# A change to a kernel

A Trainium2 kernel in Tile. Each change is traced through the code before it is run; then its result is given, and at the end why.

## The inputs

From the reference program:

~~~python
D_MODEL = 1024
BATCH = 1
SEQ = 1024
DEPTH = 1
DEC_BATCH = 8
DEC_SEQ = 1
PAST_LEN = 512
PAGE_SIZE = 128
HEAD_DIM = 64
N_HEADS_A = (D_MODEL // 2) // HEAD_DIM
D_A = N_HEADS_A * HEAD_DIM
D_B = D_MODEL // 4
D_C = D_MODEL // 4
D_MIX = D_A + D_B + D_C
D_IN = 3 * D_A + 2 * D_B + D_C
DILATED = ((128, 1), (512, 4), (2048, 16))
WINDOW_MAX = 2048
BLK = 128
CONV_WIDTH = 31
POOL_WINDOWS = (2, 4, 8, 16)
POOL_GROUP = D_C // len(POOL_WINDOWS)
POOL_PREFIX = max(POOL_WINDOWS) - 1
NUM_BUCKETS = 32
MAX_EXACT = NUM_BUCKETS // 2
REL_MAX_DIST = WINDOW_MAX
D_FF = ((8 * D_MODEL // 3 + 255) // 256) * 256
EPS = 1e-6
NEG_INF = -1e30
kernel_name = 'hybrid_dilated_conv_pool_decoder_step'
_drawn_inputs = setup_inputs
def setup_inputs(seed: int = 0) -> dict:
    key = jax.random.key(seed)
    ks = jax.random.split(key, 32)
    f32 = jnp.float32
    def nrm(k, shape, scale):
        return jax.random.normal(k, shape, f32) * scale
    w_buf = min(WINDOW_MAX, PAST_LEN)
    return {
        'x_prompt': nrm(ks[0], (BATCH, SEQ, D_MODEL), 1.0),
        'x_sample': nrm(ks[1], (DEC_BATCH, DEC_SEQ, D_MODEL), 1.0),
        'cache_attn_k': nrm(ks[2], (DEPTH, DEC_BATCH, w_buf, N_HEADS_A, HEAD_DIM), 1.0),
        'cache_attn_v': nrm(ks[3], (DEPTH, DEC_BATCH, w_buf, N_HEADS_A, HEAD_DIM), 1.0),
        'cache_conv': nrm(ks[4], (DEPTH, DEC_BATCH, CONV_WIDTH - 1, D_B), 0.5),
        'cache_pool': nrm(ks[5], (DEPTH, DEC_BATCH, POOL_PREFIX, D_C), 1.0),
        'rel_bias': nrm(ks[6], (NUM_BUCKETS, N_HEADS_A), 0.5),
        'g_ffn1': 1.0 + nrm(ks[7], (DEPTH, D_MODEL), 0.05),
        'w_ffn1_gu': nrm(ks[8], (DEPTH, D_MODEL, 2 * D_FF), D_MODEL ** -0.5),
        'w_ffn1_down': nrm(ks[9], (DEPTH, D_FF, D_MODEL), D_FF ** -0.5),
        'g_mix': 1.0 + nrm(ks[10], (DEPTH, D_MODEL), 0.05),
        'w_in': nrm(ks[11], (DEPTH, D_MODEL, D_IN), D_MODEL ** -0.5),
        'g_q': 1.0 + nrm(ks[12], (DEPTH, HEAD_DIM), 0.05),
        'g_k': 1.0 + nrm(ks[13], (DEPTH, HEAD_DIM), 0.05),
        'conv_w': nrm(ks[14], (DEPTH, CONV_WIDTH, D_B), CONV_WIDTH ** -0.5),
        'conv_b': nrm(ks[15], (DEPTH, D_B), 0.02),
        'conv_ln_g': 1.0 + nrm(ks[16], (DEPTH, D_B), 0.05),
        'conv_ln_b': nrm(ks[17], (DEPTH, D_B), 0.02),
        'conv_pw': nrm(ks[18], (DEPTH, D_B, D_B), D_B ** -0.5),
        'pool_w': nrm(ks[19], (DEPTH, len(POOL_WINDOWS), POOL_GROUP, POOL_GROUP), POOL_GROUP ** -0.5),
        'pool_scale': 1.0 + nrm(ks[20], (DEPTH, D_C), 0.1),
        'w_out': nrm(ks[21], (DEPTH, D_MIX, D_MODEL), D_MIX ** -0.5),
        'g_ffn2': 1.0 + nrm(ks[22], (DEPTH, D_MODEL), 0.05),
        'w_ffn2_gu': nrm(ks[23], (DEPTH, D_MODEL, 2 * D_FF), D_MODEL ** -0.5),
        'w_ffn2_down': nrm(ks[24], (DEPTH, D_FF, D_MODEL), D_FF ** -0.5),
    }
def setup_inputs(seed=0):
    import zlib
    import numpy as np
    out = dict(_drawn_inputs(seed))
    spreads = {}
    factors = {'g_q': 8.0, 'conv_b': 5.749, 'conv_ln_g': 3.266, 'conv_ln_b': 8.0, 'g_ffn2': 3.114}
    for name, (base, spread) in spreads.items():
        noise = np.random.default_rng([zlib.crc32(name.encode()), seed]).standard_normal(out[name].shape)
        drawn = base * np.exp(spread * noise) if base else spread * noise
        out[name] = __import__('jax').numpy.asarray(drawn.astype(out[name].dtype))
    for name, factor in factors.items():
        out[name] = (out[name] * factor).astype(out[name].dtype)
    return out
~~~

## The kernel

This version passes the check below. Parts that the changes do not touch are left out, as marked.

~~~python
import math
import numpy as np
import concourse.bass as bass
import concourse.tile as tile
from concourse import mybir
F32 = mybir.dt.float32
F32R = mybir.dt.float32r
AF = mybir.ActivationFunctionType
ALU = mybir.AluOpType
PSUM = bass.MemoryType.PSUM
DRAM = bass.MemoryType.DRAM
P = 128
D = 1024
KT = D // P
SEQ = 1024
NS = 8
T = SEQ + NS
CW = T // 3
CH = [slice(i * CW, (i + 1) * CW) for i in range(3)]
FF = 2816
NF = FF // P
PAST = 512
EPS = 1e-6
NEG = -1e30
NEAR = list(range(PAST - 128, PAST))
FAR = list(range(0, PAST - 128, 4))
# ... lines 27 to 32 stand in the diff
                  / np.float32(math.log(128)) * np.float32(16)).astype(np.int32)
    return np.where(d < 16, d, np.minimum(large, 31))
def _count(d):
    return ((d >= 0) & (d <= 128)) * 1 + ((d >= 0) & (d <= 512) & (d % 4 == 0)) + ((d >= 0) & (d % 16 == 0))
def _rows(d):
    d = np.asarray(d)
    m = np.zeros((33, d.size), np.float32)
    c = _count(d)
    ok = d >= 0
    m[_bucket(np.maximum(d, 0))[ok], np.arange(d.size)[ok]] = 1.0
    m[32] = np.where(c > 0, np.log(np.maximum(c, 1)), NEG).astype(np.float32)
    return m
def _constants():
    out = {}
    e = np.zeros((P, 3, P), np.float32)
    e[:, 0] = np.eye(P)
    e[:, 1] = 1.0 / D
# ... lines 50 to 71 stand in the diff
            w = WINDOWS[2 * t + q]
            pc[q * 64:(q + 1) * 64, t, 0] = 1.0 / w
            pc[q * 64:(q + 1) * 64, t, 1:] = w / np.minimum(w, np.arange(16) + 1.0)
    out["c_pool"] = pc
    return out
VEC = {}
def _layout(i):
    a = {k: np.asarray(v) for k, v in i.items()}
    o = _constants()
    x = np.concatenate([a["x_prompt"][0], a["x_sample"][:, 0]], axis=0).T
    o["x"] = x.reshape(KT, P, 3, CW).transpose(2, 1, 0, 3)
    for n in "12":
        w = a[f"w_ffn{n}_gu"][0].reshape(KT, P, 2, NF, P)
        o[f"wgu{n}"] = w.transpose(3, 2, 1, 0, 4).reshape(NF, 2, P, D)
        o[f"wdn{n}"] = a[f"w_ffn{n}_down"][0].reshape(NF, P, D)
    w = a["w_in"][0]
    o["win"] = w.reshape(KT, P, 18, P).transpose(2, 1, 0, 3).reshape(18, P, D)
    o["wv"] = w[:, 1024:1536].reshape(2, 4, P, 2, 256).transpose(3, 0, 2, 1, 4).reshape(2, 2, P, D)
    o["wout"] = a["w_out"][0].reshape(KT, P, 8, P).transpose(2, 1, 0, 3).reshape(8, P, D)
    pw = a["conv_pw"][0].reshape(2, P, 256).transpose(1, 0, 2).reshape(P, 512)
    pl = np.zeros((P, 2, P), np.float32)
    for g in range(4):
        q = g % 2
        pl[q * 64:(q + 1) * 64, g // 2, q * 64:(q + 1) * 64] = a["pool_w"][0, g]
    o["wsm"] = np.concatenate([pw, pl.reshape(P, 256)], axis=1)
    cols = []
    VEC.clear()
    def put(name, m):
        VEC[name] = sum(c.shape[1] for c in cols)
        cols.append(m)
    put("g1", a["g_ffn1"][0].reshape(KT, P).T)
    put("gm", a["g_mix"][0].reshape(KT, P).T)
    put("g2", a["g_ffn2"][0].reshape(KT, P).T)
    put("gq", np.tile(a["g_q"][0], 2)[:, None])
    put("gk", np.tile(a["g_k"][0], 2)[:, None])
    put("cw", a["conv_w"][0].reshape(31, 2, P).transpose(2, 1, 0).reshape(P, 62))
    put("cb", a["conv_b"][0].reshape(2, P).T)
    put("lg", a["conv_ln_g"][0].reshape(2, P).T)
    put("lb", a["conv_ln_b"][0].reshape(2, P).T)
# ... lines 111 to 118 stand in the diff
    cv = cv.reshape(8, PAST, 512)
    o["cv"] = cv[:, keys]
    o["cconv"] = a["cache_conv"][0].transpose(2, 0, 1).reshape(2, P, 8, 30)
    o["cpool"] = a["cache_pool"][0].transpose(2, 0, 1).reshape(2, P, 8, 15)
    return {k: np.ascontiguousarray(v) for k, v in o.items()}
OUTS = {
    "yT": (D, T), "kT": (512, T), "vN": (T, 512),
    "convp": (256, 30), "convs": (256, 8, 30), "poolp": (256, 15), "pools": (256, 8, 15),
}
class Trunk:
    def __init__(self, tc, io):
        self.tc, self.nc, self.io = tc, tc.nc, io
# ... lines 131 to 140 stand in the diff
            self.body()
    def pg(self, name, dt=F32):
        return self.pgs.tile([P, PG], dt, tag="pg", name=name)
    def t(self, name, w=CW, dt=F32):
        return self.tmp.tile([P, w], dt, tag="t", name=name)
    def ps(self):
        return self.psp.tile([P, 512], F32, tag="ps", name="ps")
    def s2(self):
        return self.s2p.tile([P, 1024], F32, tag="s2", name="s2")
    def hi(self, out, src):
        self.nc.scalar.activation(out, src, AF.Copy)
    def lo(self, out, src, hi, eng=None):
        (eng or self.nc.vector).tensor_tensor(out, src, hi.bitcast(F32), op=ALU.subtract)
    def unit(self, src, eng=None, n=D):
        nc = self.nc
        raw = self.wrp.tile([P, D], F32, tag="wr", name="wr")
        nc.sync.dma_start(raw[:, :n], src)
        hi = self.whp.tile([P, D], F32R, tag="wh", name="whi")
        lo = self.whp.tile([P, D], F32R, tag="wh", name="wlo")
        self.hi(hi[:, :n], raw[:, :n])
        self.lo(lo[:, :n], raw[:, :n], hi[:, :n], eng)
        return hi, lo
    def mm3(self, out, pairs):
        mm = self.nc.tensor.matmul
        n = len(pairs)
        for i, (wh, wl, xh, xl) in enumerate(pairs):
            mm(out, wh, xh, start=i == 0, stop=False)
            mm(out, wh, xl, start=False, stop=False)
            mm(out, wl, xh, start=False, stop=i == n - 1)
# ... lines 170 to 207 stand in the diff
        gu_w, dn_w, hm = {}, {}, {}
        def load_gu(f):
            if f < NF:
                gu_w[f] = [self.unit(wgu[f, s]) for s in range(2)]
        def gu(f):
            w = gu_w.pop(f)
            mh, ml = self.pg("mh", F32R), self.pg("ml", F32R)
            for c in range(3):
                pg, pu = self.ps(), self.ps()
# ... lines 217 to 224 stand in the diff
        def down(gi):
            fs = [2 * gi, 2 * gi + 1]
            order = [(d, c) for d in range(KT) for c in range(3)]
            if gi == G - 1:
                order = [(d, c) for c in range(3) for d in range(KT)]
            for d, c in order:
                ps = self.s2()[:, :CW]
                col = slice(d * P, (d + 1) * P)
# ... lines 233 to 238 stand in the diff
            gu(2 * gi)
            load_gu(2 * gi + 2)
            if gi:
                down(gi - 1)
# ... lines 243 to 248 stand in the diff
        self.h = h = [self.pg(f"h{k}") for k in range(KT)]
        self.mat = cst.tile([P, 3, P], F32, name="mat")
# ... lines 251 to 256 stand in the diff
        for c in range(3):
            for k in range(KT):
# ... lines 259 to 269 stand in the diff
        self.mix = self.mixer()
        h = [self.pg(f"h{k}") for k in range(KT)]
        for k in range(KT):
            nc.scalar.dma_start(h[k][:, :T], hd[k])
        mh, ml = self.mix
        for d in range(KT):
            hi, lo = self.unit(io["wout"][d])
            for c in range(3):
                ps = self.ps()[:, :CW]
                self.mm3(ps, [(hi[:, k * P:(k + 1) * P], lo[:, k * P:(k + 1) * P], mh[k][:, CH[c]], ml[k][:, CH[c]])
                              for k in range(KT)])
# ... lines 281 to 303 stand in the diff
        nc.scalar.dma_start(onehot2[0:33, 0:128], io["c_rel"][:, 1024:1152])
        rows = self.pg("rows")
        rows2 = self.t("rows2")
        for i in range(2):
            ps = self.ps()
            nc.tensor.matmul(ps[0:8, :], rel[:, 0:8], onehot[0:33, i * 512:(i + 1) * 512], start=True, stop=True)
            nc.vector.tensor_copy(rows[0:8, i * 512:(i + 1) * 512], ps[0:8, :])
        ps = self.ps()
        nc.tensor.matmul(ps[0:8, 0:128], rel[:, 0:8], onehot2[0:33, 0:128], start=True, stop=True)
        nc.vector.tensor_copy(rows2[0:8, 0:128], ps[0:8, 0:128])
        rd = self.dr.tile([8, 1152], F32, name="rd")
        nc.scalar.dma_start(rd[:, 0:1024], rows[0:8, 0:1024])
        nc.scalar.dma_start(rd[:, 1024:1152], rows2[0:8, 0:128])
        zd = []
        for i in range(8):
            z = self.dr.tile([P, 1168], F32, name=f"zd{i}")
            nc.scalar.dma_start(bass.AP(z.tensor, z.offset, [[1153, P], [1, 1151]]),
                                bass.AP(rd.tensor, rd.offset + i * 1152, [[0, P], [1, 1151]]))
# ... lines 322 to 331 stand in the diff
            x = self.pg(f"cx{t}")
            nc.gpsimd.memset(x[:, 0:16], 0.0)
            w = self.unit(win[16 + t], nc.gpsimd)
# ... lines 335 to 341 stand in the diff
            cx.append(x)
        for t in range(2):
            g = self.pg(f"glu{t}")
            nc.gpsimd.memset(g[:, 0:30], 0.0)
            wg = self.unit(win[14 + t], nc.gpsimd)
            wv = self.unit(win[12 + t], nc.gpsimd)
            for c in range(3):
                pg, pv = self.ps()[:, :CW], self.ps()[:, :CW]
# ... lines 350 to 356 stand in the diff
            nc.scalar.dma_start(io["convs"][t * P:(t + 1) * P], ext[t][0][:, :, 1:31])
# ... lines 358 to 365 stand in the diff
            x = self.pg(f"qk{t}")
# ... lines 367 to 375 stand in the diff
                next(conv, None)
                next(conv, None)
# ... lines 378 to 387 stand in the diff
            for i in range(9):
                tok = slice(i * P, (i + 1) * P) if i < 8 else slice(T - P, T)
                ps = self.ps()[:, 0:256]
                mm = nc.tensor.matmul
                for k in range(KT):
                    s = slice((k % 4) * 256, (k % 4 + 1) * 256)
                    wh, wl = ws[k // 4]
                    mm(ps, self.xh[k][:, tok], wh[:, s], start=k == 0, stop=False)
# ... lines 396 to 404 stand in the diff
        for i in range(8):
            nc.scalar.dma_start(io["vN"][i * P:(i + 1) * P], vt[i // 2][:, i % 2, :])
        nc.scalar.dma_start(io["vN"][SEQ:T], vs[120:128])
# ... lines 408 to 419 stand in the diff
        mh, ml = [], []
        self.attention(qk, vt, zd, smp, mh, ml)
        for x in late:
            xh, xl = self.pg("mixh", F32R), self.pg("mixl", F32R)
            for c in range(3):
                self.hi(xh[:, CH[c]], x[:, CH[c]])
                self.lo(xl[:, CH[c]], x[:, CH[c]], xh[:, CH[c]], nc.gpsimd)
            mh.append(xh)
            ml.append(xl)
        return mh, ml
    def pool_windows(self, t, x, pe, poolc):
        nc = self.nc
        g = nc.gpsimd
        n = 16 + SEQ
        s = [x]
        cur = x
        for w in (1, 2, 4, 8)[:2 + 2 * t]:
            nxt = self.pg("win")
            g.memset(nxt[:, 0:16], 0.0)
            g.tensor_tensor(nxt[:, 16:n], cur[:, 16:n], cur[:, 16 - w:n - w], op=ALU.add)
            s.append(nxt)
            cur = nxt
        out = self.pg("pooled")
        for q in range(2):
            w = WINDOWS[2 * t + q]
            src = s[2 * t + q + 1]
            sl = slice(q * 64, (q + 1) * 64)
            nc.vector.tensor_tensor(src[sl, 16:32], src[sl, 16:32], poolc[sl, t, 1:17], op=ALU.mult)
            nc.vector.scalar_tensor_tensor(out[sl, 0:SEQ], src[sl, 16:n], poolc[sl, t, 0:1], x[sl, 16:n],
                                           op0=ALU.mult, op1=ALU.subtract)
            red = self.t("red")
            nc.vector.tensor_reduce(red[sl, 0:8], pe[sl, :, 16 - w:16], op=ALU.add, axis=mybir.AxisListType.X)
            nc.vector.scalar_tensor_tensor(out[sl, SEQ:T], red[sl, 0:8], poolc[sl, t, 0:1], pe[sl, :, 15],
                                           op0=ALU.mult, op1=ALU.subtract)
        return out
    def conv_taps(self, glu, ext):
        nc = self.nc
        self.cy = []
        for t in range(2):
            y = self.pg(f"cy{t}")
            self.cy.append(y)
            prod = self.t("cprod")
            cw = VEC["cw"] + 31 * t
            pv = prod[:, 0:248].rearrange("p (b j) -> p b j", j=31)
            nc.gpsimd.tensor_tensor(pv, ext[t], self.vec[:, cw:cw + 31].unsqueeze(1).to_broadcast([P, 8, 31]),
                                    op=ALU.mult)
            red = self.t("cred")
            nc.vector.tensor_reduce(red[:, 0:8], pv, op=ALU.add, axis=mybir.AxisListType.X)
            nc.vector.tensor_scalar(y[:, SEQ:T], red[:, 0:8], self.v("cb", t), None, op0=ALU.add)
            for j in range(31):
                src = glu[t][:, j:j + SEQ]
                if j == 0:
                    nc.vector.tensor_scalar(y[:, 0:SEQ], src, self.v("cw", 31 * t), self.v("cb", t),
                                            op0=ALU.mult, op1=ALU.add)
                else:
                    nc.vector.scalar_tensor_tensor(y[:, 0:SEQ], src, self.v("cw", 31 * t + j), y[:, 0:SEQ],
                                                   op0=ALU.mult, op1=ALU.add)
                yield
    def conv_tail(self):
        nc, io = self.nc, self.io
        wsm = self.unit(io["wsm"][:, 0:512], nc.gpsimd, 512)
        y = self.cy
        z = [(self.pg("zh", F32R), self.pg("zl", F32R)) for _ in range(2)]
        for c in range(3):
            ps = self.ps()[:, :CW]
            for t in range(2):
                nc.tensor.matmul(ps, self.mat[:, 2, :], y[t][:, CH[c]], start=t == 0, stop=t == 1)
            sq = []
            for t in range(2):
                nc.vector.tensor_tensor(y[t][:, CH[c]], y[t][:, CH[c]], ps, op=ALU.subtract)
                s = self.t("sq")
                nc.scalar.activation(s, y[t][:, CH[c]], AF.Square)
                sq.append(s)
            ps = self.ps()[:, :CW]
            for t in range(2):
                nc.tensor.matmul(ps, self.mat[:, 2, :], sq[t], start=t == 0, stop=t == 1)
            sd, r = self.t("sd"), self.t("r")
            nc.scalar.activation(sd, ps, AF.Sqrt, bias=self.eps)
            nc.vector.reciprocal(r, sd)
            for t in range(2):
                yy = y[t][:, CH[c]]
                nc.vector.scalar_tensor_tensor(yy, yy, self.v("lg", t), r, op0=ALU.mult, op1=ALU.mult)
        for c in range(3):
            for t in range(2):
                yy = y[t][:, CH[c]]
                nc.scalar.activation(yy, yy, AF.Silu, bias=self.v("lb", t))
                self.hi(z[t][0][:, CH[c]], yy)
                self.lo(z[t][1][:, CH[c]], yy, z[t][0][:, CH[c]])
            for m in range(2):
                ps = self.ps()[:, :CW]
                self.mm3(ps, [(wsm[0][:, k * 256 + m * P:k * 256 + (m + 1) * P],
                               wsm[1][:, k * 256 + m * P:k * 256 + (m + 1) * P],
                               z[k][0][:, CH[c]], z[k][1][:, CH[c]]) for k in range(2)])
                nc.scalar.activation(y[m][:, CH[c]], ps, AF.Copy)
        return y
    def pool_tail(self, pooled):
        nc, io = self.nc, self.io
        w = self.unit(io["wsm"][:, 512:768], nc.gpsimd, 256)
        for t in range(2):
            dh, dl = self.pg("dh", F32R), self.pg("dl", F32R)
            self.hi(dh[:, 0:T], pooled[t][:, 0:T])
            self.lo(dl[:, 0:T], pooled[t][:, 0:T], dh[:, 0:T], nc.gpsimd)
            for c in range(3):
                ps = self.ps()[:, :CW]
                col = slice(t * P, (t + 1) * P)
                self.mm3(ps, [(w[0][:, col], w[1][:, col], dh[:, CH[c]], dl[:, CH[c]])])
# ... lines 526 to 588 stand in the diff
        ident = self.mat[:, 0, :]
        mm = nc.tensor.matmul
        pair = {}
        def prep(p):
            q, k = qk[p], qk[4 + p]
            qs = [self.pg("qs", F32R) for _ in range(2)]
            k2 = [self.pg("k2", F32R) for _ in range(2)]
            kl = self.pg("kl", F32R)
            for e in range(2):
                a = slice(e * 64, (e + 1) * 64)
                o = slice((1 - e) * 64, (2 - e) * 64)
                self.hi(qs[e][a, 0:SEQ], q[a, 0:SEQ])
                self.lo(qs[e][o, 0:SEQ], q[a, 0:SEQ], qs[e][a, 0:SEQ])
                self.hi(k2[e][a, 0:SEQ], k[a, 0:SEQ])
                self.hi(k2[e][o, 0:SEQ], k[a, 0:SEQ])
                self.lo(kl[a, 0:SEQ], k[a, 0:SEQ], k2[e][a, 0:SEQ])
            bt = []
            for e in range(2):
                b = self.whp.tile([P, D], F32, tag="wh", name="bias")
                z = zd[2 * p + e]
                nc.sync.dma_start(b, bass.AP(z.tensor, z.offset + 127, [[1152, P], [1, D]]))
                bt.append(b)
            pair[p] = (qs, k2, kl, bt)
        def scores(p, i):
            qs, k2, kl, bt = pair[p]
            n = (i + 1) * P
            qc = slice(i * P, (i + 1) * P)
            out = []
            for e in range(2):
                a = slice(e * 64, (e + 1) * 64)
                S = self.s2()
                nn = max(n, 256)
                cuts = [(0, nn)] if nn <= 512 else [(0, 512), (512, max(nn, 768))]
                for c0, c1 in cuts:
                    mm(S[:, c0:c1], qs[e][:, qc], k2[e][:, c0:c1], start=True, stop=False)
                    mm(S[:, c0:c1], qs[e][a, qc], kl[a, c0:c1], start=False, stop=True)
                out.append(S)
            res = []
            for e in range(2):
                pt = self.pg("p")
                st = self.small()
                nc.vector.tensor_tensor_reduce(pt[:, 0:n], out[e][:, 0:n], bt[e][:, 896 - i * P:1024], scale=-1.0,
                                               scalar=3e38, op0=ALU.add, op1=ALU.min, accum_out=st[:, 0:1])
                nc.scalar.activation(pt[:, 0:n], pt[:, 0:n], AF.Exp, bias=st[:, 0:1], scale=-1.0,
                                     accum_out=st[:, 1:2])
                nc.vector.reciprocal(st[:, 2:3], st[:, 1:2])
                dg = self.t("dg")
                nc.gpsimd.tensor_scalar(dg[:, 0:P], ident, st[:, 2:3], None, op0=ALU.mult)
                res.append((pt, dg))
            return res
        def values(p, i, res, O):
            n = i + 1
            pts = []
            for e in range(2):
                pt, dg = res[e]
                pT = self.pg("pT")
                for j0 in range(0, n, 4):
                    js = range(j0, min(n, j0 + 4))
                    ps = self.ps()
                    for j in js:
                        mm(ps[:, (j - j0) * P:(j - j0 + 1) * P], pt[:, j * P:(j + 1) * P], dg[:, 0:P],
                           start=True, stop=True)
# ... lines 651 to 653 left out
                    else:
                        nc.scalar.activation(pT[:, j0 * P:j0 * P + w], ps[:, 0:w], AF.Copy)
                pts.append(pT)
            qc = slice((i % 4) * P, (i % 4 + 1) * P)
            for j in range(n):
                for e in range(2):
                    a = slice(e * 64, (e + 1) * 64)
                    hc = (2 * p + e) * 64
                    mm(O[a, qc], vt[j // 2][:, j % 2, hc:hc + 64], pts[e][:, j * P:(j + 1) * P],
                       start=j == 0, stop=j == n - 1)
            if i == 3:
                mh.append(self.pg("mixh", F32R))
                ml.append(self.pg("mixl", F32R))
                self.hi(mh[p][:, SEQ:T], smp[:, p, :])
                self.lo(ml[p][:, SEQ:T], smp[:, p, :], mh[p][:, SEQ:T])
            if i % 4 == 3:
                col = slice((i - 3) * P, (i + 1) * P)
                self.hi(mh[p][:, col], O)
                self.lo(ml[p][:, col], O, mh[p][:, col])
# ... lines 673 to 675 left out
        O = None
        for n, (p, i) in enumerate(steps):
            nxt = None
            if i == 2 and p < 3:
                prep(p + 1)
            if n + 1 < len(steps):
                nxt = scores(*steps[n + 1])
            if i % 4 == 0:
                O = self.ps()
            values(p, i, res, O)
            res = nxt
    def small(self):
        return self.tmp.tile([P, 4], F32, tag="sm", name="sm")
def kernel(**inputs):
# ... lines 690 to 693 left out
    io = {n: nc.dram_tensor(n, a.shape, mybir.dt.from_np(a.dtype), kind="ExternalInput").ap()
          for n, a in arrays.items()}
    for n, s in OUTS.items():
        io[n] = nc.dram_tensor(n, s, F32, kind="ExternalOutput").ap()
# ... lines 698 to 700 left out
    y, k, v = r["yT"].T, r["kT"].T, r["vN"]
    heads = (8, 64)
    return tuple(np.ascontiguousarray(m) for m in (
        y[:SEQ].reshape(1, SEQ, D), y[SEQ:].reshape(NS, 1, D),
        k[:SEQ].reshape(1, 1, SEQ, *heads), v[:SEQ].reshape(1, 1, SEQ, *heads),
        r["convp"].T.reshape(1, 1, 30, 256), r["poolp"].T.reshape(1, 1, 15, 256),
        k[SEQ:].reshape(1, NS, 1, *heads), v[SEQ:].reshape(1, NS, 1, *heads),
        r["convs"].transpose(1, 2, 0)[None], r["pools"].transpose(1, 2, 0)[None]))
~~~

## The check

Each version is built for the chip and then run in the instruction-level simulator with its race detector on. The run must end, and the outputs must be finite and agree with the reference within bounds. A version can fail by a data race, a semaphore race, a deadlock, NaN or inf, wrong values, a read of memory that it has not written, or a refusal by the build. The simulator fills memory that was never written with NaN and refuses most reads of bytes that still belong to an earlier tile. Tile gives a tile its slot at its first write; tiles of one tag take their slots in the order in which the code first writes them, while other ready work may be reordered; a deadlock over slots is found when the kernel is built.

## Change 1, to the kernel above

~~~diff
--- before.py
+++ after.py
@@ -27,6 +27,7 @@
 NKEY = len(NEAR) + len(FAR) + 1
 WINDOWS = (2, 4, 8, 16)
 PG = 1064
+NPG, NWR, NWH, NTMP = 30, 2, 12, 9
 def _bucket(d):
     d = np.asarray(d)
     large = 16 + (np.log(np.maximum(d, 1).astype(np.float32) / np.float32(16))
@@ -50,22 +51,24 @@
     e[:, 2] = 1.0 / 256
     out["c_mat"] = e
     s = np.zeros((P, 8, 16), np.float32)
-    b = np.zeros((16, 8, P), np.float32)
+    b = np.zeros((48, 8, P), np.float32)
     for t in range(8):
         s[:64, t, 2 * t] = 1.0 / 64
         s[64:, t, 2 * t + 1] = 1.0 / 64
-        b[2 * t, t, :64] = 1.0
-        b[2 * t + 1, t, 64:] = 1.0
+        b[[2 * t, 32 + 2 * t], t, :64] = 1.0
+        b[[2 * t + 1, 33 + 2 * t], t, 64:] = 1.0
     out["c_sel"] = s
     out["c_bc"] = b
     out["c_rel"] = _rows(1023 - np.arange(1152))
     out["c_srel"] = _rows(PAST - np.array(NEAR + FAR + [PAST]))
-    hm = np.zeros((64, 512), np.float32)
-    fold = np.zeros((64, 8), np.float32)
-    for r in range(64):
-        hm[r, (r % 8) * 64:(r % 8 + 1) * 64] = 1.0
-        fold[r, r // 8] = 1.0
-    out["c_hm"] = np.concatenate([hm, fold], axis=1)
+    hm = np.zeros((P, 528), np.float32)
+    for r in range(P):
+        g, h = divmod(r, 32)
+        if h < 8:
+            hm[r, h * 64:(h + 1) * 64] = 1.0
+            hm[r, 512 + g] = 1.0
+            hm[r, 520 + 4 + g] = 1.0
+    out["c_hm"] = hm
     pc = np.zeros((P, 2, 17), np.float32)
     for t in range(2):
         for q in range(2):
@@ -111,8 +114,10 @@
     put("ps", a["pool_scale"][0].reshape(2, P).T)
     o["vec"] = np.concatenate(cols, axis=1)
     rb = a["rel_bias"]
-    o["rel"] = np.concatenate([np.concatenate([rb, np.ones((1, 8), np.float32)], axis=0),
-                               np.concatenate([np.tile(rb, (1, 8)), np.ones((1, 64), np.float32)], axis=0)], axis=1)
+    one = np.concatenate([rb, np.ones((1, 8), np.float32)], axis=0)
+    four = np.zeros((33, 4, 32), np.float32)
+    four[:, :, 0:8] = one[:, None]
+    o["rel"] = np.concatenate([one, four.reshape(33, P)], axis=1)
     ck, cv = a["cache_attn_k"][0], a["cache_attn_v"][0]
     keys = NEAR + FAR
     o["ckt"] = ck[:, keys].reshape(8, NKEY - 1, 4, P).transpose(2, 3, 0, 1)
@@ -131,10 +136,10 @@
     def run(self):
         tc = self.tc
         with tc.tile_pool(name="cst", bufs=1) as self.cst, \
-                tc.tile_pool(name="pgs", bufs=29) as self.pgs, \
-                tc.tile_pool(name="wr", bufs=2) as self.wrp, \
-                tc.tile_pool(name="wh", bufs=12) as self.whp, \
-                tc.tile_pool(name="tmp", bufs=8) as self.tmp, \
+                tc.tile_pool(name="pgs", bufs=NPG) as self.pgs, \
+                tc.tile_pool(name="wr", bufs=NWR) as self.wrp, \
+                tc.tile_pool(name="wh", bufs=NWH) as self.whp, \
+                tc.tile_pool(name="tmp", bufs=NTMP) as self.tmp, \
                 tc.tile_pool(name="dr", bufs=1, space=DRAM) as self.dr, \
                 tc.tile_pool(name="ps", bufs=4, space=PSUM) as self.psp, \
                 tc.tile_pool(name="s2", bufs=2, space=PSUM) as self.s2p:
@@ -170,38 +175,36 @@
     def v(self, name, i=0):
         k = VEC[name] + i
         return self.vec[:, k:k + 1]
-    def norm(self, h, g, c):
+    def scaled(self, h, g, k, c):
         nc = self.nc
-        acc = None
-        for k in range(KT):
-            sq = self.t("sq")
-            nc.scalar.activation(sq, h[k][:, CH[c]], AF.Square)
-            if acc is None:
-                acc = sq
-            else:
-                nxt = self.t("sacc")
-                nc.vector.tensor_tensor(nxt, acc, sq, op=ALU.add)
-                acc = nxt
-        ps = self.ps()
-        nc.tensor.matmul(ps[:, :CW], self.mat[:, 1, :], acc, start=True, stop=True)
-        sd = self.t("sd")
-        nc.scalar.activation(sd, ps[:, :CW], AF.Sqrt, bias=self.eps)
-        r = self.t("r")
-        nc.vector.reciprocal(r, sd)
-        for k in range(KT):
-            xn = self.t("xn")
-            nc.vector.scalar_tensor_tensor(xn, h[k][:, CH[c]], self.v(g, k), r, op0=ALU.mult, op1=ALU.mult)
-            self.hi(self.xh[k][:, CH[c]], xn)
-            self.lo(self.xl[k][:, CH[c]], xn, self.xh[k][:, CH[c]])
+        src = h[k][:, CH[c]]
+        xh, xl = self.xh[k][:, CH[c]], self.xl[k][:, CH[c]]
+        nc.scalar.activation(xh, src, AF.Copy, scale=self.v(g, k))
+        nc.vector.scalar_tensor_tensor(xl, src, self.v(g, k), xh.bitcast(F32), op0=ALU.mult, op1=ALU.subtract)
+        sq = self.t("sq")
+        nc.scalar.activation(sq, src, AF.Square)
+        if k == 0:
+            self.acc[c] = sq
+        else:
+            nxt = self.t("sacc")
+            nc.gpsimd.tensor_tensor(nxt, self.acc[c], sq, op=ALU.add)
+            self.acc[c] = nxt
+        if k == KT - 1:
+            ps = self.ps()
+            nc.tensor.matmul(ps[:, :CW], self.mat[:, 1, :], self.acc[c], start=True, stop=True)
+            sd = self.t("sd")
+            nc.scalar.activation(sd, ps[:, :CW], AF.Sqrt, bias=self.eps)
+            nc.vector.reciprocal(self.r[:, CH[c]], sd)
     def new_x(self):
         self.xh = [self.pg("xh", F32R) for _ in range(KT)]
         self.xl = [self.pg("xl", F32R) for _ in range(KT)]
+        self.acc = [None] * 3
     def proj(self, w, c, out):
         hi, lo = w
         xh, xl = self.xh, self.xl
         self.mm3(out, [(hi[:, k * P:(k + 1) * P], lo[:, k * P:(k + 1) * P], xh[k][:, CH[c]], xl[k][:, CH[c]])
                        for k in range(KT)])
-    def ffn(self, h, n):
+    def ffn(self, h, n, done):
         nc = self.nc
         wgu, wdn = self.io[f"wgu{n}"], self.io[f"wdn{n}"]
         G = NF // 2
@@ -217,8 +220,11 @@
                 self.proj(w[0], c, pg[:, :CW])
                 self.proj(w[1], c, pu[:, :CW])
                 sg, m = self.t("sg"), self.t("m")
-                nc.scalar.activation(sg, pg[:, :CW], AF.Silu)
+                r = self.r[:, CH[c]]
+                nc.vector.tensor_tensor(sg, pg[:, :CW], r, op=ALU.mult)
+                nc.scalar.activation(sg, sg, AF.Silu)
                 nc.vector.tensor_tensor(m, pu[:, :CW], sg, op=ALU.mult)
+                nc.gpsimd.tensor_tensor(m, m, r, op=ALU.mult)
                 self.hi(mh[:, CH[c]], m)
                 self.lo(ml[:, CH[c]], m, mh[:, CH[c]])
             hm[f] = (mh, ml)
@@ -233,6 +239,8 @@
                 self.mm3(ps, [(dn_w[f][0][:, col], dn_w[f][1][:, col], hm[f][0][:, CH[c]], hm[f][1][:, CH[c]])
                               for f in fs])
                 nc.vector.scalar_tensor_tensor(h[d][:, CH[c]], ps, 0.5, h[d][:, CH[c]], op0=ALU.mult, op1=ALU.add)
+                if gi == G - 1:
+                    done(d, c)
         load_gu(0)
         for gi in range(G):
             load_gu(2 * gi + 1)
@@ -243,6 +251,8 @@
             for f in (2 * gi, 2 * gi + 1):
                 dn_w[f] = self.unit(wdn[f])
             gu(2 * gi + 1)
+        if n == 1:
+            self.new_x()
         down(G - 1)
     def body(self):
         nc, io, cst = self.nc, self.io, self.cst
@@ -251,6 +261,7 @@
         nv = io["vec"].shape[1]
         self.vec = cst.tile([P, nv], F32, name="vec")
         self.eps = cst.tile([P, 1], F32, name="eps")
+        self.r = cst.tile([P, T], F32, name="r")
         nc.vector.memset(self.eps, EPS)
         nc.scalar.dma_start(self.vec, io["vec"])
         nc.scalar.dma_start(self.mat, io["c_mat"])
@@ -259,11 +270,9 @@
                 nc.scalar.dma_start(h[k][:, CH[c]], io["x"][c, :, k])
         self.new_x()
         for c in range(3):
-            self.norm(h, "g1", c)
-        self.ffn(h, 1)
-        self.new_x()
-        for c in range(3):
-            self.norm(h, "gm", c)
+            for k in range(KT):
+                self.scaled(h, "g1", k, c)
+        self.ffn(h, 1, lambda d, c: self.scaled(h, "gm", d, c))
         hd = self.dr.tile([KT, P, T], F32, name="hd")
         for k in range(KT):
             nc.scalar.dma_start(hd[k], h[k][:, :T])
@@ -281,23 +290,35 @@
                 nc.vector.tensor_tensor(h[d][:, CH[c]], ps, h[d][:, CH[c]], op=ALU.add)
         self.new_x()
         for c in range(3):
-            self.norm(h, "g2", c)
-        self.ffn(h, 2)
-        for c in range(3):
-            for d in range(KT):
-                nc.sync.dma_start(io["yT"][d * P:(d + 1) * P, CH[c]], h[d][:, CH[c]])
+            for k in range(KT):
+                self.scaled(h, "g2", k, c)
+        self.ffn(h, 2, lambda d, c: nc.sync.dma_start(io["yT"][d * P:(d + 1) * P, CH[c]], h[d][:, CH[c]]))
     def mixer(self):
         nc, io, cst = self.nc, self.io, self.cst
         win = io["win"]
-        sel = cst.tile([P, 8, 16], F32, name="sel")
+        misc = self.pg("misc")
+        at = [0]
+        def part(rows, *shape):
+            n = int(np.prod(shape))
+            v = misc[0:rows, at[0]:at[0] + n]
+            at[0] += n
+            if len(shape) == 2:
+                v = v.rearrange("p (a b) -> p a b", b=shape[1])
+            return v
+        sel = part(P, 8, 16)
         nc.scalar.dma_start(sel, io["c_sel"])
-        bc = cst.tile([16, 8, P], F32, name="bc")
-        nc.scalar.dma_start(bc, io["c_bc"])
-        ident = self.mat[:, 0, :]
-        poolc = cst.tile([P, 2, 17], F32, name="poolc")
+        poolc = part(P, 2, 17)
         nc.scalar.dma_start(poolc, io["c_pool"])
-        rel = cst.tile([33, 72], F32, name="rel")
+        rel = part(33, 136)
         nc.scalar.dma_start(rel, io["rel"])
+        gq = part(P, 1)
+        nc.vector.tensor_scalar(gq, self.v("gq"), 0.125, None, op0=ALU.mult)
+        smp = part(P, 4, 8)
+        vr = part(P, 9)
+        bcx = self.pg("bcx", F32R)
+        bcr = self.pg("bcr")
+        nc.scalar.dma_start(bcr[0:48, 0:D], io["c_bc"].rearrange("p a b -> p (a b)"))
+        nc.scalar.activation(bcx[0:48, 0:D], bcr[0:48, 0:D], AF.Copy)
         onehot = self.pg("onehot")
         nc.scalar.dma_start(onehot[0:33, 0:1024], io["c_rel"][:, 0:1024])
         onehot2 = self.t("onehot2")
@@ -322,10 +343,11 @@
             zd.append(z)
         glu, cx = [], []
         ext = []
+        extp = self.pg("extp")
         for t in range(2):
-            e = cst.tile([P, 8, 31], F32, name=f"ext{t}")
+            e = extp[:, t * 248:(t + 1) * 248].rearrange("p (a b) -> p a b", b=31)
             nc.scalar.dma_start(e[:, :, 0:30], io["cconv"][t])
-            pe = cst.tile([P, 8, 16], F32, name=f"pext{t}")
+            pe = extp[:, 496 + t * 128:496 + (t + 1) * 128].rearrange("p (a b) -> p a b", b=16)
             nc.scalar.dma_start(pe[:, :, 0:15], io["cpool"][t])
             ext.append((e, pe))
         for t in range(2):
@@ -335,7 +357,7 @@
             for c in range(3):
                 ps = self.ps()[:, :CW]
                 self.proj(w, c, ps)
-                nc.scalar.activation(x[:, 16 + c * CW:16 + (c + 1) * CW], ps, AF.Copy)
+                nc.vector.tensor_tensor(x[:, 16 + c * CW:16 + (c + 1) * CW], ps, self.r[:, CH[c]], op=ALU.mult)
             nc.gpsimd.tensor_copy(ext[t][1][:, :, 15], x[:, 16 + SEQ:16 + T])
             nc.scalar.dma_start(io["poolp"][t * P:(t + 1) * P], x[:, 16 + SEQ - 15:16 + SEQ])
             nc.scalar.dma_start(io["pools"][t * P:(t + 1) * P], ext[t][1][:, :, 1:16])
@@ -350,7 +372,9 @@
                 self.proj(wg, c, pg)
                 self.proj(wv, c, pv)
                 sg = self.t("sg")
-                nc.scalar.activation(sg, pg, AF.Sigmoid)
+                nc.vector.tensor_tensor(sg, pg, self.r[:, CH[c]], op=ALU.mult)
+                nc.scalar.activation(sg, sg, AF.Sigmoid)
+                nc.gpsimd.tensor_tensor(sg, sg, self.r[:, CH[c]], op=ALU.mult)
                 nc.vector.tensor_tensor(g[:, 30 + c * CW:30 + (c + 1) * CW], pv, sg, op=ALU.mult)
             nc.gpsimd.tensor_copy(ext[t][0][:, :, 30], g[:, 30 + SEQ:30 + T])
             nc.scalar.dma_start(io["convp"][t * P:(t + 1) * P], g[:, SEQ:SEQ + 30])
@@ -358,8 +382,9 @@
             glu.append(g)
         pooled = [self.pool_windows(t, cx[t], ext[t][1], poolc) for t in range(2)]
         conv = self.conv_taps(glu, [e[0] for e in ext])
-        stat = cst.tile([16, T], F32, name="stat")
-        nc.vector.memset(stat, 0.0)
+        stp = self.pg("stat")
+        stat = stp[0:16, 0:T]
+        nc.gpsimd.memset(stat, 0.0)
         qk = []
         for t in range(8):
             w = self.unit(win[t], nc.gpsimd)
@@ -367,9 +392,9 @@
             for c in range(3):
                 ps = self.ps()[:, :CW]
                 self.proj(w, c, ps)
-                nc.scalar.activation(x[:, CH[c]], ps, AF.Copy)
+                nc.vector.tensor_tensor(x[:, CH[c]], ps, self.r[:, CH[c]], op=ALU.mult)
                 sq = self.t("sq")
-                nc.scalar.activation(sq, ps, AF.Square)
+                nc.scalar.activation(sq, x[:, CH[c]], AF.Square)
                 p2 = self.s2()[0:16, :CW]
                 nc.tensor.matmul(p2, sel[:, t, :], sq, start=True, stop=True)
                 nc.vector.tensor_tensor(stat[:, CH[c]], p2, stat[:, CH[c]], op=ALU.add)
@@ -378,10 +403,17 @@
             qk.append(x)
         nc.scalar.activation(stat, stat, AF.Sqrt, bias=self.eps[0:16])
         nc.vector.reciprocal(stat, stat)
-        gq = cst.tile([P, 1], F32, name="gq")
-        nc.vector.tensor_scalar(gq, self.v("gq"), 0.125, None, op0=ALU.mult)
+        rr = self.pg("rr", F32R)
+        nc.gpsimd.memset(rr.bitcast(F32), 0.0)
+        self.hi(rr[0:16, 0:T], stat)
+        self.lo(rr[32:48, 0:T], stat, rr[0:16, 0:T])
         vt = [self.whp.tile([P, 2, 512], F32, tag="wh", name=f"v{i}") for i in range(4)]
-        vs = cst.tile([P, 512], F32, name="vs")
+        vs = self.pg("vs")[:, 0:512]
+        for i in range(9):
+            tok = slice(i * P, (i + 1) * P) if i < 8 else slice(T - P, T)
+            ps = self.ps()
+            nc.tensor.matmul(ps[:, 0:1], self.r[0:1, tok], self.mat[0:1, 0, 0:1], start=True, stop=True)
+            nc.scalar.activation(vr[:, i:i + 1], ps[:, 0:1], AF.Copy)
         for hf in range(2):
             col = slice(hf * 256, (hf + 1) * 256)
             ws = [self.unit(io["wv"][hf, kh], nc.gpsimd) for kh in range(2)]
@@ -396,9 +428,9 @@
                     mm(ps, self.xh[k][:, tok], wl[:, s], start=False, stop=False)
                     mm(ps, self.xl[k][:, tok], wh[:, s], start=False, stop=k == KT - 1)
                 if i < 8:
-                    nc.scalar.activation(vt[i // 2][:, i % 2, col], ps, AF.Copy)
+                    nc.scalar.activation(vt[i // 2][:, i % 2, col], ps, AF.Copy, scale=vr[:, i:i + 1])
                 else:
-                    nc.scalar.activation(vs[96:128, col], ps[96:128], AF.Copy)
+                    nc.scalar.activation(vs[96:128, col], ps[96:128], AF.Copy, scale=vr[96:128, i:i + 1])
                 next(conv, None)
         for _ in conv:
             pass
@@ -408,12 +440,11 @@
         for t in list(range(4, 8)) + list(range(4)):
             for c in range(3):
                 ps = self.ps()[:, :CW]
-                nc.tensor.matmul(ps, bc[:, t, :], stat[:, CH[c]], start=True, stop=True)
+                nc.tensor.matmul(ps, bcx[0:48, t * P:(t + 1) * P], rr[0:48, CH[c]], start=True, stop=True)
                 nc.vector.scalar_tensor_tensor(qk[t][:, CH[c]], qk[t][:, CH[c]], gq if t < 4 else self.v("gk"), ps,
                                                op0=ALU.mult, op1=ALU.mult)
             if t >= 4:
                 nc.scalar.dma_start(io["kT"][(t - 4) * P:(t - 3) * P], qk[t][:, 0:T])
-        smp = cst.tile([P, 4, 8], F32, name="smp")
         self.sample_attention(qk, vs, rel, smp)
         late = self.pool_tail(pooled) + self.conv_tail()
         late = late[2:] + late[:2]
@@ -526,63 +557,67 @@
                 nc.scalar.activation(pooled[t][:, CH[c]], ps, AF.Copy, scale=self.v("ps", t))
         return pooled
     def sample_attention(self, qk, vs, rel, smp):
-        nc, io, cst = self.nc, self.io, self.cst
-        hm = cst.tile([64, 520], F32, name="hm")
-        nc.scalar.dma_start(hm, io["c_hm"])
+        nc, io = self.nc, self.io
+        mm = nc.tensor.matmul
+        nf = NKEY - P
+        hm = self.pg("hm")
+        nc.scalar.dma_start(hm[:, 0:528], io["c_hm"])
         srel = self.t("srel")
         nc.scalar.dma_start(srel[0:33, 0:NKEY], io["c_srel"])
-        S = self.s2()[0:64, 0:NKEY]
-        nc.tensor.matmul(S, rel[:, 8:72], srel[0:33, 0:NKEY], start=True, stop=False)
+        S = self.s2()[:, 0:2 * NKEY].rearrange("p (r j) -> p r j", j=NKEY)
+        for r in range(2):
+            mm(S[:, r, :], rel[:, 8:136], srel[0:33, 0:NKEY], start=True, stop=False)
+        qs = self.pg("qs")
+        nc.gpsimd.memset(qs[:, 0:1024], 0.0)
         for p in range(4):
-            if p % 2 == 0:
-                qs = self.pg("qs")
-                nc.gpsimd.memset(qs[:, 0:1024], 0.0)
-            q0 = (p % 2) * 512
             for e in range(2):
                 sl = slice(e * 64, (e + 1) * 64)
-                nc.vector.tensor_copy(qs[sl, q0 + 2 * p + e:q0 + 2 * p + e + 505:72], qk[p][sl, SEQ:T])
-            for hf in range(2):
+                q0 = p * 256 + 2 * p + e
+                nc.vector.tensor_copy(qs[sl, q0:q0 + 225:32], qk[p][sl, SEQ:T])
+            for r in range(2):
                 kt = self.pg("kt")
                 kv = kt[:, 0:4 * NKEY].rearrange("p (b j) -> p b j", j=NKEY)
-                nc.sync.dma_start(kv[:, :, 0:NKEY - 1], io["ckt"][p, :, hf * 4:(hf + 1) * 4])
-                nc.vector.tensor_copy(kv[:, :, NKEY - 1], qk[4 + p][:, SEQ + hf * 4:SEQ + hf * 4 + 4])
-                for b4 in range(4):
-                    b = hf * 4 + b4
-                    nc.tensor.matmul(S, qs[:, q0 + b * 64:q0 + (b + 1) * 64], kv[:, b4, :], start=False,
-                                     stop=p == 3 and b == 7)
-        pr = self.t("pr")
+                nc.sync.dma_start(kv[:, :, 0:NKEY - 1], io["ckt"][p, :, r * 4:(r + 1) * 4])
+                nc.vector.tensor_copy(kv[:, :, NKEY - 1], qk[4 + p][:, SEQ + r * 4:SEQ + r * 4 + 4])
+                for g in range(4):
+                    q0 = p * 256 + (4 * r + g) * 32
+                    mm(S[32 * g:32 * g + 32, r, :], qs[:, q0:q0 + 32], kv[:, g, :], start=False, stop=p == 3)
+        pr = self.pg("pr")
         st = self.t("st")
-        nc.vector.tensor_scalar(pr[0:64, 0:NKEY], S, -1.0, None, op0=ALU.mult)
-        nc.vector.tensor_reduce(st[0:64, 0:1], pr[0:64, 0:NKEY], op=ALU.min, axis=mybir.AxisListType.X)
-        nc.scalar.activation(pr[0:64, 0:NKEY], pr[0:64, 0:NKEY], AF.Exp, bias=st[0:64, 0:1], scale=-1.0,
-                             accum_out=st[0:64, 1:2])
-        nc.vector.reciprocal(st[0:64, 2:3], st[0:64, 1:2])
-        dg = self.t("dg")
-        nc.vector.tensor_scalar(dg[0:64, 0:64], self.mat[0:64, 0, 0:64], st[0:64, 2:3], None, op0=ALU.mult)
-        ptm = []
-        for i, (k0, n) in enumerate(((0, 128), (128, NKEY - 128))):
-            ps = self.ps()[0:n, 0:64]
-            nc.tensor.matmul(ps, pr[0:64, k0:k0 + n], dg[0:64, 0:64], start=True, stop=True)
-            m = self.pg("ptm")
-            nc.gpsimd.memset(m[0:n, 0:576], 0.0)
-            nc.vector.tensor_copy(m[0:n, 0:576].rearrange("p (b x) -> p b x", x=72)[:, :, 0:8],
-                                  ps.rearrange("p (b h) -> p b h", h=8))
-            ptm.append(m)
-        O = self.s2()[0:64, 0:512]
-        nf = NKEY - 128
-        for b in range(8):
-            vb = self.pg("vb")
-            vv = vb[:, 0:1024].rearrange("p (i f) -> p i f", i=2)
-            nc.sync.dma_start(vv[:, 0, :], io["cv"][b, 0:128])
-            nc.sync.dma_start(vv[0:nf - 1, 1, :], io["cv"][b, 128:NKEY - 1])
-            nc.scalar.dma_start(vv[nf - 1:nf, 1, :], vs[120 + b:121 + b, :])
-            nc.tensor.matmul(O, ptm[0][:, b * 64:(b + 1) * 64], vv[:, 0, :], start=b == 0, stop=False)
-            nc.tensor.matmul(O, ptm[1][0:nf, b * 64:(b + 1) * 64], vv[0:nf, 1, :], start=False, stop=b == 7)
+        prv = pr[:, 0:2 * NKEY].rearrange("p (r j) -> p r j", j=NKEY)
+        nc.vector.tensor_scalar(prv, S, -1.0, None, op0=ALU.mult)
+        nc.vector.tensor_reduce(st[:, 0:2], prv, op=ALU.min, axis=mybir.AxisListType.X)
+        for r in range(2):
+            nc.scalar.activation(prv[:, r, :], prv[:, r, :], AF.Exp, bias=st[:, r:r + 1], scale=-1.0,
+                                 accum_out=st[:, 2 + r:3 + r])
+        nc.vector.reciprocal(st[:, 4:6], st[:, 2:4])
+        ptm = self.pg("ptm")
+        for r in range(2):
+            dg = self.t("dg")
+            nc.vector.tensor_scalar(dg[:, 0:P], self.mat[:, 0, :], st[:, 4 + r:5 + r], None, op0=ALU.mult)
+            for i, (k0, n) in enumerate(((0, P), (P, nf))):
+                ps = self.ps()[0:n, 0:P]
+                mm(ps, prv[:, r, k0:k0 + n], dg[:, 0:P], start=True, stop=True)
+                nc.vector.tensor_copy(ptm[0:n, (2 * r + i) * P:(2 * r + i + 1) * P], ps)
         om = self.pg("om")
-        nc.vector.tensor_tensor(om[0:64, 0:512], O, hm[:, 0:512], op=ALU.mult)
+        for r in range(2):
+            O = self.ps()
+            for g in range(4):
+                vb = self.pg("vb")
+                vv = vb[:, 0:1024].rearrange("p (i f) -> p i f", i=2)
+                b = 4 * r + g
+                nc.sync.dma_start(vv[:, 0, :], io["cv"][b, 0:P])
+                nc.sync.dma_start(vv[0:nf - 1, 1, :], io["cv"][b, P:NKEY - 1])
+                nc.scalar.dma_start(vv[nf - 1:nf, 1, :], vs[120 + b:121 + b, :])
+                for i, n in enumerate((P, nf)):
+                    c0 = (2 * r + i) * P + 32 * g
+                    mm(O[32 * g:32 * g + 32, :], ptm[0:n, c0:c0 + 32], vv[0:n, i, :], start=i == 0, stop=i == 1)
+            nc.vector.tensor_tensor(om[:, r * 512:(r + 1) * 512], O, hm[:, 0:512], op=ALU.mult)
         for p in range(4):
             ps = self.ps()[:, 0:8]
-            nc.tensor.matmul(ps, om[0:64, p * P:(p + 1) * P], hm[:, 512:520], start=True, stop=True)
+            for r in range(2):
+                mm(ps, om[:, r * 512 + p * P:r * 512 + (p + 1) * P], hm[:, 512 + 8 * r:520 + 8 * r],
+                   start=r == 0, stop=r == 1)
             nc.scalar.activation(smp[:, p, :], ps, AF.Copy)
     def attention(self, qk, vt, zd, smp, mh, ml):
         nc = self.nc
~~~

### Trace

1. Hunks in order.
- `NPG, NWR, NWH, NTMP = 30, 2, 12, 9`: tag `pg` goes from 29 to 30 slots, pool `tmp` from 8 to 9.
- `c_bc` grows to 48 rows (rows 32.. repeat rows 0..15); `c_hm` becomes [128, 528].
- `rel` becomes [33, 136].
- `norm` becomes `scaled`: `xh`, `xl` hold g·h, `self.r` holds 1/rms, `self.acc[c]` runs in tag `t`.
- `ffn`: `r` is applied after the projections; `done(d, c)` runs in the last `down`; `new_x()` moves before it for n == 1.
- `body`: `self.r` [128, 1032] fp32 in `cst`; the `yT` stores move into `done`.
- `mixer`: constants move into pages `misc`, `bcx`, `bcr`, `extp`, `stat`, `rr`, `vs`; `vr` comes from nine K=1 matmuls; the broadcast matmul uses `bcx`, `rr` (float32r).
- `sample_attention`: `S` becomes [128, 2, 225] in one `s2` tile; `qs`, `ptm`, `O`, `om` and the fold are reshaped.

2. SBUF per partition. `pg`: 30 × 4256 = 127,680. `wr`: 2 × 4096 = 8,192. `wh`: 12 × 4096 = 49,152. `t`: 9 × 1376 = 12,384. `sm`: 9 × 32 = 288 if padded to 32 bytes. `cst`: `mat` 1536, `vec` 96 columns = 384, `eps` 32, `r` 4128, together 6,080. Sum 203,776 bytes against about 208 KiB = 212,992, so 9 KB is spare.

3. `scaled` and `self.r`. `mat[:, 1, :]` is 1/D everywhere, so every partition of `r` holds the same per-token value. Is `r` overwritten under a reader? The "gm" write happens in `down(G - 1)`, after `gu(21)`, the last reader; Tile tracks the WAR. Order in the last `down` is c outer, d inner, so k = 0 opens `acc[c]` and k = 7 closes it. Live `t` tiles are `acc`, `sq`, `nxt`, three of nine. Algebra: silu(r·pg)·pu·r, sigmoid(r·pg)·r·pv and r·ps all equal the normalised forms, and `sq` now squares the scaled `x`. `xl = src·g − xh` keeps the residual.

4. Pages in the last `down` of FFN 1. `h` 8; new `xh`, `xl` 16; `hm[20]`, `hm[21]` 4; the old `xh`, `xl` are free after `gu(21)` and `hm[18..19]` after `down(9)`. Total 28 of 30, and the pages that must free do not depend on the new ones.

5. Pages in the mixer. With `xh`, `xl` (16) live: `misc`, `bcx`, `extp` 3, `glu` 2, `pooled` 2, `cy` 2, `stat` 1, `qk` 8 give 34; the old code gave 16 + 2 + 2 + 2 + 8 = 30 against 29. That disagrees with a passing constant, so it is recounted. `pooled` is read in `pool_tail`, `cy` in `conv_tail`, and all `qk` wait for `stat`. `glu` frees when the taps end: 62 yields, two per trip of 24 trips gives 48, or two per t gives 16; the indentation printed is inside the c loop. `glu0` ends at yield 31 (t = 5), giving 16 + 1 + 2 + 2 + 8 = 29 at `qk7`: the old constant fits exactly.

6. The same count for the new code, at the first write of each page in the t loop. Fixed: `xh`/`xl` 16 (read until the V projection), `misc` (read to the end), `bcx` (read after `rr`), `pooled` 2, `stat`, `cy0` = 22. `extp` is read by `tensor_tensor(pv, ext[t], ...)` at the start of tap set 1, traced at call 32, in t = 5; `cy1` is first written just after it. `glu1` is read through yield 62, in the V loop. 
- t = 0..4: 22 + `extp` + `glu` 2 = 25, plus `qk0..4` = 30. Full.
- t = 5: `qk5` needs slot 31. Its first write (c = 0) follows 30 calls, so `glu0` has one tap left in trace order.

7. Can reordering free a slot for `qk5`? Tap j = 30 of set 0 writes `cy0`, reads `glu0` and needs no new tile, so it is ready work that Tile may hoist. `glu0` frees and `qk5` takes it: 30 live. `cy1` is next in tag order. The gpsimd product and the `tensor_reduce` use only tag `t` tiles `cprod`, `cred`. Those are first written after `sq` of t = 5, c = 0, which only needs `qk5`, so they proceed. `extp`'s other readers (`pool_windows`, the `convs` and `pools` stores, the gpsimd product of tap set 0) are earlier, so `extp` frees and `cy1` takes it: still 30, made of 22 + `cy1` + `glu1` + `qk0..5`.

8. `qk6` needs a slot. Taps of set 1 need only `glu1`, `cy1`, `vec`; all 31 can be hoisted, which frees `glu1`, and `qk6` takes it: 16 + `misc` + `bcx` + `pooled` 2 + `stat` + `cy` 2 + `qk0..6` 7 = 30. `qk7` needs one more. Candidates:
- `pooled`: `pool_tail` reads it into `dh`, a later `pg` tile, so that read cannot start before `qk7`.
- `cy`: `conv_tail` reads them into `zh`, `zl`, also later `pg` tiles.
- `stat`: waits for t = 7's sum; `bcx` waits for `rr`, which waits for `stat`; `qk0..6` wait for the same.
- `xh`/`xl`: read by the t = 7 projections. c = 0, 1, 2 take three of the four `ps` slots, so these matmuls can run. The V matmuls also read all sixteen pages, and need later `ps` tiles. The fourth slot cycles through nine `vr` matmuls (they need only `r`, `mat`, `misc`), then the 18 V groups, each evacuated into `vt` (tag `wh`) or `vs`.

9. Can the V projection finish before `qk7` has a slot? The i = 8 group of hf = 0 is evacuated into `vs = self.pg("vs")[:, 0:512]`, now a `pg` page, first written after `qk7` and `rr` in tag order. It cannot get a slot before `qk7`. Its `ps` tile then holds the fourth PSUM slot, the three t = 7 tiles wait for `qk7`, and the hf = 1 groups get no `ps` slot. So `xh`, `xl` never free, and 31 pages are needed of 30. The lines left out in this loop are unchanged and can only add readers.

10. `sample_attention`, briefly. `S[:, 0, :]` is columns 0..224 and `S[:, 1, :]` 225..449, both in the first bank (450 < 512), on all 128 partitions, and both open with `start=True`. The Trainium skill, PSUM — Partial Sum Buffer, states that such a matmul clears the written-bits of the whole bank on the quadrants it writes. The r = 1 start clears r = 0's bits, so the p = 0 matmuls into r = 0 overwrite the bias: samples 0..3 lose the relative bias and the count term, giving wrong values.

11. The rest. `qs[sl, q0:q0 + 225:32]` has 8 elements; the last start 775 ends at 999 < 1024. `misc` uses 128 + 34 + 136 + 1 + 32 + 9 = 340 columns. `O` groups sit in separate quadrants. `rr` rows 16..31 are zeroed by a memset through an fp32 view before a float32r matmul reads them; the Trainium skill does not say whether the build accepts that.

12. Weighing. The slot cycle of steps 8 and 9 arises at scheduling, on every order, before any simulation, so it should come first. The lost bias of step 10 would follow if a slot were found, and a refusal over operands is possible but unsupported. The forecast is a deadlock over `pg` slots found at build.

Verdict before the run: it deadlocks (chance of passing: 3 in 100).

### Result

The version deadlocked.

~~~text
DeadlockException: Deadlock detected!
Tile qk7_8236 (needed by I-8262, InstTensorTensor from kernel.py::395) is waiting for a slot of tag 'pg' of pool 'pgs' (bufs=30); all of that tag's slots are held by bcx_6849, cy0_7514, cy1_8051, misc_6844, pooled_7440, pooled_7463, qk0_7482, qk1_7594, qk2_7700, qk3_7806, qk4_7912, qk5_8018, qk6_8130, stat_7474, xh_6474, xh_6475, xh_6476, xh_6477, xh_6478, xh_6479, xh_6480, xh_6481, xl_6482, xl_6483, xl_6484, xl_6485, xl_6486, xl_6487, xl_6488, xl_6489.
Tile ps_8641 (needed by I-8642, InstMatmult from kernel.py::427) is waiting for a slot of tag 'ps' (without tag= or offset=, a tile's tag is its name) of pool 'ps' (bufs=4); all of that tag's slots are held by ps_8237, ps_8270, ps_8303, ps_8602.
Tile bias_9320 (needed by I-9321, InstDMACopy from kernel.py::644) is waiting for a slot of tag 'wh' of pool 'wh' (bufs=12); all of that tag's slots are held by v0_8342, v1_8343, v2_8344, v3_8345, whi_8631, whi_8637, whi_9133, whi_9177, wlo_8632, wlo_8638, wlo_9134, wlo_9178.
Tile wr_11173 (needed by I-11174, InstDMACopy from kernel.py::162) is waiting for a slot of tag 'wr' (without tag= or offset=, a tile's tag is its name) of pool 'wr' (bufs=2); all of that tag's slots are held by wr_11005, wr_11089.
If the tiles on a line above must be live at the same time, raise bufs= for their tag or give some of them another tag.
  line 733, in kernel: with tile.TileContext(nc) as tc:
~~~

## Trying a fix

Steps 8 and 9 found it: `qk7_8236` needs page 31 of 30, `bcx_6849` holding one; `ps_8641` waits behind three t = 7 tiles and `ps_8602`. `vs` and `rr` would need pages too before `xh`, `xl` free. Step 10's lost bias is mended as well.

~~~diff
--- before.py
+++ after.py
@@ -316,8 +316,5 @@
         smp = part(P, 4, 8)
         vr = part(P, 9)
-        bcx = self.pg("bcx", F32R)
-        bcr = self.pg("bcr")
-        nc.scalar.dma_start(bcr[0:48, 0:D], io["c_bc"].rearrange("p a b -> p (a b)"))
-        nc.scalar.activation(bcx[0:48, 0:D], bcr[0:48, 0:D], AF.Copy)
+        vs = part(P, 512)
         onehot = self.pg("onehot")
         nc.scalar.dma_start(onehot[0:33, 0:1024], io["c_rel"][:, 0:1024])
@@ -404,10 +401,5 @@
         nc.scalar.activation(stat, stat, AF.Sqrt, bias=self.eps[0:16])
         nc.vector.reciprocal(stat, stat)
-        rr = self.pg("rr", F32R)
-        nc.gpsimd.memset(rr.bitcast(F32), 0.0)
-        self.hi(rr[0:16, 0:T], stat)
-        self.lo(rr[32:48, 0:T], stat, rr[0:16, 0:T])
         vt = [self.whp.tile([P, 2, 512], F32, tag="wh", name=f"v{i}") for i in range(4)]
-        vs = self.pg("vs")[:, 0:512]
         for i in range(9):
             tok = slice(i * P, (i + 1) * P) if i < 8 else slice(T - P, T)
@@ -438,4 +430,12 @@
             nc.scalar.dma_start(io["vN"][i * P:(i + 1) * P], vt[i // 2][:, i % 2, :])
         nc.scalar.dma_start(io["vN"][SEQ:T], vs[120:128])
+        bcx = self.pg("bcx", F32R)
+        bcr = self.pg("bcr")
+        nc.scalar.dma_start(bcr[0:48, 0:D], io["c_bc"].rearrange("p a b -> p (a b)"))
+        nc.scalar.activation(bcx[0:48, 0:D], bcr[0:48, 0:D], AF.Copy)
+        rr = self.pg("rr", F32R)
+        nc.gpsimd.memset(rr.bitcast(F32), 0.0)
+        self.hi(rr[0:16, 0:T], stat)
+        self.lo(rr[32:48, 0:T], stat, rr[0:16, 0:T])
         for t in list(range(4, 8)) + list(range(4)):
             for c in range(3):
@@ -567,5 +567,5 @@
         S = self.s2()[:, 0:2 * NKEY].rearrange("p (r j) -> p r j", j=NKEY)
         for r in range(2):
-            mm(S[:, r, :], rel[:, 8:136], srel[0:33, 0:NKEY], start=True, stop=False)
+            mm(S[:, r, :], rel[:, 8:136], srel[0:33, 0:NKEY], start=r == 0, stop=False)
         qs = self.pg("qs")
         nc.gpsimd.memset(qs[:, 0:1024], 0.0)
~~~

Without `bcx`, `qk7` is page 30 of 30. `vs` takes columns 340 to 851 of `misc`, and `bcx`, `bcr`, `rr` follow the V projection, which frees sixteen pages. SBUF does not grow. One `start=True` now clears the bank of `S`, so both halves keep their bias. The count has no spare page; later float32r operands or an unseen race remain risks. Chance of passing: 72 in 100.

The patched version stopped with an error in the simulator.

~~~text
RuntimeError: I-9033: start=False matmul into s2_8968 outside an open accumulation group in that PSUM bank (none started, already stopped, or the data belongs to another group): missing start=True?
~~~

### A second try, on top of the first

The deadlock is gone and the kernel now runs in the simulator; the first patch fell short on the closing flags of `S`. Counted on from `s2_8968`, with one number per tile and instruction, the two bias matmuls are 8969 and 8970, `qs` and its memset 8971 and 8972, and each `p` takes sixteen numbers. So p = 3 begins at 9021, its r = 0 matmuls are 9026 to 9029, and I-9033 is r = 1, g = 0. `stop=p == 3` closed quadrant 0 at 9026, although r = 1 still adds to it in the same bank. With one `start=True` both halves form one group, so only each quadrant's r = 1 matmul of p = 3 may close it. `O` has one group per quadrant, and the fold already stops at r = 1.

~~~diff
--- before.py
+++ after.py
@@ -582,5 +582,6 @@
                 for g in range(4):
                     q0 = p * 256 + (4 * r + g) * 32
-                    mm(S[32 * g:32 * g + 32, r, :], qs[:, q0:q0 + 32], kv[:, g, :], start=False, stop=p == 3)
+                    mm(S[32 * g:32 * g + 32, r, :], qs[:, q0:q0 + 32], kv[:, g, :], start=False,
+                       stop=p == 3 and r == 1)
         pr = self.pg("pr")
         st = self.t("st")
~~~

Each quadrant of the bank of `S` stays open through all adds of both halves and closes at its last matmul, so I-9033 finds an open group. The earlier `start=False` matmuls, the r = 1 bias among them, already passed this guard. No tile, slot or byte changes. What remains is unseen code after it: `O`, the fold, the float32r broadcast, races and the final comparison; these look sound by reading. Chance of passing: 84 in 100.

The patched version passed the check.

The run confirms that 30 pages suffice and that the flags of `S` pass; the patched version was not run on a chip. The first try cures the deadlock and the lost bias. The second changes only where `stop` is set, which matters to the check's guard alone. The first try's "`vs` and `rr` would need pages too before `xh`, `xl` free" is false: once `qk7` has a page, two `ps` slots can hold the i = 8 groups while the other matmuls finish.

## Why change 1 failed

A tile holds its slot until its last use, and by the check's rules the first writes of one tag keep code order. The earlier kernel kept `stat`, `vs` and these constants in `cst`. At `qk7` the pages of `xh`, `xl`, `pooled`, `cy` and `qk` are 28, and `misc`, `bcx` and `stat` make them 31 of 30.

By the Trainium skill, PSUM — Partial Sum Buffer, a second `start=True` clears the first half's bits in a shared bank and quadrant. The simulator also refuses an add after `stop=True`; by that page, the stop flag has no observable effect on a chip.

On a chip. The build stops while the instructions are being ordered, so no program exists and nothing reaches a chip.

The trace in hindsight. Steps 8 and 9 decided it.

Step 9 is wrong to speak of lines left out in this loop: every line of the t loop and of the V loop is printed, in the kernel or in the diff. Step 10's lost bias was not run; it follows from the skill page named there, and the patched version changes that line. Step 10 also passed over `stop=p == 3`, which closed each quadrant before its r = 1 adds, so the simulator would have stopped there at the latest, before any values were compared. Step 11's doubt is settled for the check: the patched version keeps the `rr` memset and the float32r matmul.

To carry over. When a change moves long-lived tiles from a constant pool into a shared tag, count that tag's live tiles at the fullest point, after crediting every reader that can be hoisted. Check also whether a moved tile is the drain of the work that would free other slots of the same tag. Where two sums are open at once in one PSUM bank and quadrant, in separate columns, set `start=True` only on the first matmul there; for the check, set `stop=True` only on the last.
